# A change to a kernel

A Trainium2 kernel in raw Bass. Each change is traced through the code before it is run; then its result is given, and at the end why.

## The inputs

From the reference program:

~~~python
D_MODEL = 1024
BATCH = 1
SEQ = 512
DEPTH = 1
D_MIX = D_MODEL
DN_WIDTH = D_MIX // 2
DN_HEAD_K = 128
DN_HEAD_V = 128
DN_HEADS = DN_WIDTH // DN_HEAD_V
CONV_WIDTH = 4
CHUNK = 64
DF_WIDTH = D_MIX - DN_WIDTH
DF_HEAD_QK = 64
DF_HEAD_V = 2 * DF_HEAD_QK
DF_HEADS = DF_WIDTH // DF_HEAD_V
Q_BLOCK = 128
EPS = 1e-6
DN_QK = DN_HEADS * DN_HEAD_K
DN_V = DN_HEADS * DN_HEAD_V
DF_QK = DF_HEADS * 2 * DF_HEAD_QK
DF_V = DF_HEADS * DF_HEAD_V
COL_SIZES = (DN_QK, DN_QK, DN_V, DN_V, DN_HEADS, DN_HEADS, DF_QK, DF_QK, DF_V, DF_V)
IN_COLS = sum(COL_SIZES)
COL_OFFSETS = tuple(int(o) for o in np.cumsum(COL_SIZES)[:-1])
N_META = 16
D_FF = 2816
RET_HEADS = 4
RET_DK = 256
RET_DV = 512
RET_CHUNK = 128
ATT_HEADS = 8
ATT_DH = 128
IDX_HEADS = 8
IDX_DH = 64
TOPK_MAX = 256
DSA_QBLOCK = 32
ROPE_THETA = 10000.0
RET_QK = RET_HEADS * RET_DK
RET_V = RET_HEADS * RET_DV
ATT_W = ATT_HEADS * ATT_DH
IDX_Q = IDX_HEADS * IDX_DH
D_IN = sum(IN_SPLITS)
_drawn_inputs = setup_inputs
def setup_inputs(seed=0):
    out = dict(first_inputs(seed))
    for name, value in second_inputs(seed + 1).items():
        if name != "x":
            out[name + "_2"] = value
    return out
def setup_inputs(seed=0):
    import zlib
    import numpy as np
    out = dict(_drawn_inputs(seed))
    spreads = {}
    factors = {'q_gain': 2.765,
     'k_gain': 3.041,
     'lambda_q1': 8.0,
     'lambda_k1': 8.0,
     'lambda_k2': 21.64,
     'df_out_gain': 2.93,
     'ffn1_norm_2': 5.893,
     'mix_norm_2': 4.23,
     'ffn2_norm_2': 7.811,
     'final_norm_2': 8.269,
     'lambda_q2': 3.98}
    for name, (base, spread) in spreads.items():
        noise = np.random.default_rng([zlib.crc32(name.encode()), seed]).standard_normal(out[name].shape)
        drawn = base * np.exp(spread * noise) if base else spread * noise
        out[name] = __import__('jax').numpy.asarray(drawn.astype(out[name].dtype))
    for name, factor in factors.items():
        out[name] = (out[name] * factor).astype(out[name].dtype)
    return out
~~~

## The kernel

This version passes the check below. Parts that the changes do not touch are left out, as marked.

~~~python
from contextlib import ExitStack
import numpy as np
import concourse.bass as bass
from concourse import mybir
F32 = mybir.dt.float32
F32R = mybir.dt.float32r
ALU = mybir.AluOpType
ACT = mybir.ActivationFunctionType
AX = mybir.AxisListType
P = 128
D = 1024
KD = D // P
T = 512
M = 16
TT = M + T
HALF = TT // 2
TQ = slice(M, TT)
NQ = T // P
EPS = 1e-6
LN_EXP = "natural_log_exp_and_others"
NEG = -1.0e30
DN_WORK = "decay qg attn n inv_t inv join join_b y kdec kbg u".split()
DN_H = 4
LAMBDA_INIT = 0.8 - 0.6 * 1.0
DF_H = 4
DF_STEPS = DF_H * NQ
CH = 64
D_FF = 2816
KF = D_FF // P
RET_H = 4
RET_DK = 256
RET_WIDTHS = [T - max(kt * P - M, 0) for kt in range(NQ)]
ROPE_THETA = 10000.0
ATT_SCALE = 128 ** -0.5
IDX_SCALE = (64 ** -0.5) * (8 ** -0.5)
TAKEN = -3.0e38
ATT_H = 8
K_TOP = 128
SLOTS = 4
RING = 4
LO_PIECES = 4
SQUARES_BEFORE_LAST = 1 + 3 * 2 * KD + RET_H * 8
OUT_PARTS = [(0, 2), (2, 4), (4, KD - 1), (KD - 1, KD)]
def results():
# ... lines 45 to 57 left out
    def aside():
        nonlocal point
        for key in aside_results(point):
            add(key, 4 if key == ("dv", 1) else 1 if key in ASIDE_DENSE else 0)
        point += 1
# ... lines 63 to 125 left out
    for j in range(KD):
        add(("ao", j), 1)
    for hd in range(RET_H):
        for j in range(1 if hd else 0, 2):
# ... lines 130 to 154 left out
def ffn_results(add, i):
    for f in range(KF):
        add(("gate", i, f), 1)
        if f == 0:
            add(("norm", 2 * i - 1))
        add(("up", i, f), 1)
    for d in range(KD):
        if (i, d) == (2, KD - 1):
            add(("down", i, "first half"))
            add(("norm", 4))
        add(("down", i, d), 3)
FIRST = [("qkv", j) for j in range(8)] + [("ab",)] + [("qkv", j) for j in range(8, 12)]
TURN_GATES = 9
def norms_after(at):
    return (2 * (at - 8), 2 * (at - 8) + 1) if 8 <= at < 12 else ()
POINTS = 18
ASIDE_DENSE = [("dqk", 0), ("dqk", 4), ("dv", 1)] + [("dqk", j + c) for j in range(1, 4) for c in (0, 4)] + \
    [("dz", j) for j in range(4)] + [("z", j) for j in range(4)]
DF_SLOTS = [POINTS * n + p for n, ps in ((1, range(8, 18, 2)), (2, range(2, 18, 2)), (3, range(2, 14, 2))) for p in ps]
FIRST_POINT = -1
DEAL = [4] + \
# ... lines 176 to 180 left out
LAST_POINT = FIRST_POINT + len(DEAL)
assert len(DF_SLOTS) == DF_STEPS + 3 and DF_SLOTS[-1] < POINTS * NQ <= LAST_POINT
def aside_units():
    return [(key, u) for key in ASIDE_DENSE for u in range(32 if key[0] == "dv" else 8)]
def dense_points():
    units, points = aside_units(), []
    for p, count in enumerate(DEAL, FIRST_POINT):
        for _ in range(count):
            if points and units[len(points)][1] == 0:
                p = max(p, points[-1] + 1)
            points.append(max([p] + points[-1:]))
    assert len(points) == len(units)
    return points
ASIDE_UNITS = aside_units()
DENSE_POINTS = dense_points()
def dense_done(key):
    return max(p for p, unit in zip(DENSE_POINTS, ASIDE_UNITS) if unit[0] == key)
def aside_blocks(p):
    ends = [at for at, (key, u) in zip(DENSE_POINTS, ASIDE_UNITS) if u % 8 == 7]
    return sum(at < p for at in ends)
for _j in range(4):
    assert dense_done(("dqk", 4 + _j)) + 5 < DF_SLOTS[NQ * _j]
assert dense_done(("dv", 1)) + 1 < DF_SLOTS[0] and max(DENSE_POINTS) < LAST_POINT
HO_POINT = {**{n: POINTS * (n + 1) + 2 for n in range(NQ - 1)}, **{4 + j: DF_SLOTS[NQ * j + 6] + 2 for j in range(4)}}
LATE_HEADS = [3]
SILU_POINT = {63 + j: j for j in range(4)}
HEADS_OUT = [4, 5, 6, 7, 0, 1, 2, 3]
def norm_point(i):
    p = dense_done(("dqk", i)) + 1
    return p + 1 if (p + 1) % POINTS == POINTS - 1 else p
def norm_at(p, stage):
    return [i for i in range(8) if norm_point(i) + stage == p]
def df_at(slot, late):
    s = DF_SLOTS.index(slot) - late
    return s if 0 <= s < DF_STEPS else None
def aside_results(p):
    keys = [k for key in ASIDE_DENSE if dense_done(key) == p for k in ([("dv", 0), key] if key[0] == "dv" else [key])]
    keys += [("hn", 8 + i) for i in norm_at(p, 1)]
    keys += [("ho", i) for i, first in HO_POINT.items() if first + 1 == p]
    if p in DF_SLOTS:
        for name, late in (("S", 0), ("PT", 2), ("PV", 3)):
            s = df_at(p, late)
            if s is not None:
                keys.append((name, s // NQ, s % NQ))
    return keys
IX_STEPS = (NQ - 1) * 4
ATT_STEPS = ATT_H * NQ
PAIR_STEPS = 2 * NQ
TOP_ROUNDS = K_TOP // 8
TOP_EARLY = range(4, IX_STEPS)
TOP_LATE = {0: 1, 1: 1, 2: 1, 3: 1, 4: 2, 5: 1}
GATES_EARLY = 5
OUT_EARLY = 2
HEADS_EARLY = ATT_H - 2
def att_step(s):
    pair, r = divmod(s, PAIR_STEPS)
    return pair, r % 2, r // 2
def att_head(s):
    pair, j, _ = att_step(s)
    return 2 * pair + j
def projection_keys(g):
    if g == ATT_H // 2:
        return [(("ga", j), 1) for j in range(GATES_EARLY, KD)]
    return [((name, g, j), 1) for j in range(2) for name in ("ak", "aq")] + [(("av", g, 0), 0), (("av", g, 1), 2)]
def projection_units(g):
    units = []
    for key, _ in projection_keys(g):
        if key[0] == "av":
            units += [(key, n, k, 1) for n in (range(NQ) if key[2] == 0 else [NQ]) for k in range(KD)]
        else:
            units += [(key, None, k, 2) for k in range(KD)]
    if g == ATT_H // 2:
        units += [(("ao", j), None, k, 2) for j in range(OUT_EARLY) for k in range(HEADS_EARLY)]
    return units
def beside(s):
    units = projection_units(0)
    return units[0:4] if s < 0 else units[4 + 2 * s:6 + 2 * s] if s < IX_STEPS else units[4 + 2 * s:]
def done_beside(s):
    units, keys = beside(s), dict(projection_keys(0))
    last = {u[0]: u for u in projection_units(0)}
    return [(u[0], keys[u[0]]) for u in units if u == last[u[0]]]
def fill_places():
    units, complete = {}, {}
    for g in range(ATT_H // 2):
        todo = projection_units(g + 1)
        cost, places, before = sum(u[3] for u in todo), 2 * PAIR_STEPS, 0
        for u in todo:
            at = 2 * PAIR_STEPS * g + before * places // cost
            units.setdefault(at, []).append(u)
            before += u[3]
            if u[0][0] != "ao" and (u is todo[-1] or todo[todo.index(u) + 1][0] != u[0]):
                complete.setdefault(at, []).append(u[0])
    return units, complete
FILL, FILLED = fill_places()
def filled(at):
    return [(key, dict(projection_keys(key[1] if key[0] != "ga" else ATT_H // 2))[key]) for key in FILLED.get(at, [])]
RESULTS = results()
ROTATED = [k for k, _ in RESULTS if k[0] in ("ik", "iq", "aq", "ak")]
PLACE = {}
FREE = {}
_bank, _count, _main, _delta, _first = {}, {}, 1, 0, 0
for _key, _ in RESULTS:
    if _key[0] in ("sm", "gcb", "N0", "A0", "U0", "Z", "Tt", "dU", "kt", "vt", "u", "wT", "wS", "o", "dS") or \
            _key[0] == "hn" or _key[0] == "ho" and _key[1] in HO_POINT:
        _p = (5 + _delta % 3, 1)
        _delta += 1
    elif _key in ASIDE_DENSE:
        _p = {("dv", 1): (2, 2), ("dqk", 4): (0, 1)}.get(_key, (4, 1))
    elif _key in [("ho", i) for i in LATE_HEADS]:
        _p = (6 + LATE_HEADS.index(_key[1]), 1)
    elif _key[0] == "wo":
        _p = ([0, 1, 2, 3, 5, 7, 4, 6][_key[1]], 1)
    elif _key[0] in ("qkv", "ab", "ab_t"):
        _p = (_first % 4, 1)
        _first += 1
    elif _key == ("norm", 0):
        _p = (6, 1)
        _main += 1
    elif _key[0] == "S" or _key == ("dv", 0):
        _p = (0, 2)
    elif _key[0] in ("aq", "ak", "av", "AS", "AP", "AV") or _key[0] == "ga" and _key[1] >= GATES_EARLY:
        _p = {"aq": (2, 1), "ak": (0, 2), "AV": (3, 1), "AS": (4, 2), "AP": (6, 2),
              "av": ((0, 2), (2, 1))[_key[-1] % 2], "ga": ((0, 1), (2, 1), (1, 1))[_key[-1] % GATES_EARLY % 3]}[_key[0]]
    elif _key[0] == "is":
        _p = (4 + 2 * (_key[2] % 2), 2)
    elif _key[0] == "ga":
        _p = (4 + _key[1] % 4, 1)
    elif _key[0] == "ao" and _key[1] < OUT_EARLY:
        _p = (2 * _key[1], 1)
    elif _key[0] == "iq":
        _p = ([4, 0, 2, 3][_key[1]], 1)
    elif _key == ("iw_t",):
        _p = (5, 1)
    elif _key[0] == "lam":
        _p = (3, 1)
    elif _key[0] in ("PT", "PV"):
        _p = (2 + (_key[0] == "PV"), 1)
    else:
        _p = (2 * (_main % SLOTS), 2)
        _main += 1
    _count[_p] = _count.get(_p, 0) + 1
    PLACE[_key] = (*_p, _count[_p])
    FREE[_key] = sorted({_bank[b] for b in range(_p[0], _p[0] + _p[1]) if b in _bank}, key=str)
    for b in range(_p[0], _p[0] + _p[1]):
        _bank[b] = _key
BLOCK = {}
READY = {}
_b = _g = _s = 0
for _key, _n in RESULTS:
    BLOCK[_key] = _b
    _b += _n
    if _n:
        READY[_key] = ("used", _b)
    elif _key[0] in ("dv", "rv"):
        READY[_key] = ("used", _b + 4)
    elif _key[0] in ("hn", "ho"):
        _s += 1
        READY[_key] = ("summed", _s)
    else:
        _g += 1
        READY[_key] = ("result", _g)
BLOCKS = _b
BLOCKS_PADDED = -(-BLOCKS // RING) * RING
CONST = {}
def constants():
    i = np.arange(P)
    s, c = i[:, None], i[None, :]
    same = (s // CH) == (c // CH)
    parts = {
        "ident": s == c,
        "ones": s == s + 0 * c,
        "ones64": (s // 64) == (c // 64),
        "tri": same & (s <= c),
        "suffix": same & (s > c),
    }
    for l in range(6):
        w = 2 ** l
        parts[f"join{l}"] = (s // (2 * w) == c // (2 * w)) & (s % (2 * w) >= w) & (c % (2 * w) < w)
    causal = np.zeros((P, T), np.float32)
    causal[:, T - P:] = np.where(c > s, np.float32(NEG), np.float32(0))
    parts = {"ident": parts.pop("ident"), "ones": parts.pop("ones"), "causal": causal, **parts}
    out, at = [], 0
    for name, m in parts.items():
        CONST[name] = (at, at + m.shape[1])
        at += m.shape[1]
        out.append(np.broadcast_to(m, (P, m.shape[1])).astype(np.float32))
    return np.ascontiguousarray(np.concatenate(out, 1))
N_CONST = constants().shape[1]
CAUSAL = CONST["causal"][0]
N_KEPT = CONST["causal"][1]
def rotations():
    pos = np.arange(TT, dtype=np.float32)
    def table(d, copies, signed):
        inv = np.float32(ROPE_THETA) ** (-np.arange(0, d, 2, dtype=np.float32) / np.float32(d))
        angle = (pos[:, None] * inv[None, :].astype(np.float32)).astype(np.float32).T
        cos, sin = np.cos(angle), np.sin(angle)
        cos = np.concatenate([cos] * copies)
        sin = np.concatenate([sin * (-1 if signed and k % 2 == 0 else 1) for k in range(copies)])
        return [cos, sin]
    t = table(128, 2, True) + table(64, 4, True) + table(256, 1, False)
    return np.ascontiguousarray(np.stack(t).transpose(1, 0, 2).astype(np.float32))
def retention_decay():
    out = np.zeros((P, RET_H, TT), np.float64)
    k, q = np.arange(P)[:, None], np.arange(TT)[None, :]
    for hd in range(RET_H):
        log_g = float(np.log1p(-np.float32(2.0 ** (-5.0 - hd))))
        out[:, hd] = np.where(q >= k, np.exp(log_g * np.maximum(q - k, 0)), 0.0)
    return (out * RET_DK ** -0.5).astype(np.float32)
SMALL = {}
_at = 0
for _name, _w in (("norm_gain", 8), ("conv", 48), ("dn_gain", 1), ("q_gain", 1), ("k_gain", 1), ("df_gain", 1),
                  ("a_log", 4), ("dt_bias", 4), ("lq1", 1), ("lk1", 1), ("lq2", 1), ("lk2", 1),
                  ("f1_gain", 8), ("mix_gain", 8), ("f2_gain", 8), ("final_gain", 8)):
    SMALL[_name] = (_at, _at + _w)
    _at += _w
N_SMALL = _at
class Own:
    def __init__(self, engine, sem):
        self.engine, self.sem, self.count, self.last = engine, sem, 0, None
    def own(self, ins):
        self.count += 1
        ins.then_inc(self.sem, 1)
        self.last = (self.sem, self.count)
    def sig(self, ins, sem, value):
        ins.then_inc(sem, 1)
        self.last = (sem, value)
    def sync(self):
        self.engine.wait_ge(*self.last)
def build(nc, w_dram, x_dram, meta_dram, const_dram, small_dram, rot_dram, dec_dram, out_dram):
    with ExitStack() as ctx:
        def sb(name, shape, dt=F32, scope=ctx):
            return scope.enter_context(nc.sbuf_tensor(name, shape, dt))
        def sem(name):
            return ctx.enter_context(nc.semaphore(name))
        w_raw = [sb(f"w_raw{i}", [P, 1024]) for i in range(RING)]
        w_hi = [sb(f"w_hi{i}", [P, 1024], F32R) for i in range(RING)]
        w_lo = [sb(f"w_lo{i}", [P, 1024], F32R) for i in range(RING)]
        h = sb("h", [P, KD, TT])
        const = sb("const", [P, N_KEPT])
# ... lines 420 to 424 left out
        psum = [ctx.enter_context(nc.psum_tensor(f"slot{i}", [P, 1024], F32)) for i in range(SLOTS)]
# ... lines 426 to 578 left out
        def ret_scores(buffer, kt):
            at = sum(RET_WIDTHS[:kt])
            return buffer[:, at:at + RET_WIDTHS[kt]]
        rs0, squares0 = dsz[:, 0, :], [dqk[:, k, :] for k in range(KD)]
        def halves(ap):
            return ap.rearrange("p (a c) -> p a c", a=2)
        def ps_all(key):
            return halves(slot(key)[:])[:, :, 0:HALF]
        def evac_in(key, g):
            s_, v = evac_at(key)
            return s_, v + g
        def K(name):
            a, b = CONST[name]
            return const[:, a:b] if b <= N_KEPT else const1[:, a - N_KEPT:b - N_KEPT]
        def sml(name, j=0, w=1):
            a = SMALL[name][0] + j
            return small[:, a:a + w]
        def wait_result(eng, key):
            kind, value = READY[key]
            eng.wait_ge({"used": s_used, "summed": s_sqd, "result": s_res}[kind], value)
        def evac_at(key):
            bank, n, count = PLACE[key]
            return s_evac[bank, n], count
        def wait_evac(eng, key):
            eng.wait_ge(*evac_at(key))
        def slot(key):
            bank, n, _ = PLACE[key]
            return psum[bank // 2][:, bank % 2 * 512:(bank % 2 + n) * 512]
# ... lines 607 to 609 left out
        def heads(ap):
            return ap.rearrange("p (h c) -> p h c", h=4)
        DNV = ["gB", "dt", "T", "Ns0", "qg", "Ns1", "Ns2", "Ns3", "Ns4"]
# ... lines 613 to 631 left out
        def _(act):
            A = Own(act, s_a)
            made = {"w": 0, "sq": 0, "rs": 0, "x": 0, "table": None}
            def w_split(upto):
                while made["w"] < min(upto + 1, BLOCKS_PADDED):
                    b = made["w"]
                    act.wait_ge(s_raw[b % RING], 16 * (b // RING + 1))
                    if b >= RING:
                        act.wait_ge(s_used, b - RING + 1)
                    nc.scalar.activation(w_hi[b % RING][:], w_raw[b % RING][:], ACT.Copy).then_inc(s_hi, 1)
                    made["w"] += 1
            def ahead(key, blocks=1):
                w_split(BLOCK[key] + blocks - 1 + RING - 1)
            def squares(srcs):
                for src in srcs:
                    q = made["sq"]
                    if q >= KD + 2:
                        act.wait_ge(s_sqd, q - KD - 1)
                    w = src.shape[-1]
                    nc.scalar.activation(square[q % 2][:, 0:w], src, ACT.Square).then_inc(s_sq, 1)
                    made["sq"] += 1
            def squares_chunk(n):
                q = made["sq"]
                act.wait_ge(s_sqd, q - KD - 1)
                nc.scalar.activation(heads(square[q % 2][:, 0:T]), qkv[:, 0:4, n * P:n * P + P], ACT.Square).then_inc(s_sq, 1)
                made["sq"] += 1
# ... lines 658 to 674 left out
            def x_high(n, k0=0, c0=0, dst=x_hi):
                for k in range(k0, k0 + n):
                    m = made["x"]
                    act.wait_ge(s_xt, m + 1)
                    o = dst[:, k, c0:TT] if dst is x_hi else dst[:, k, :]
                    A.sig(nc.scalar.activation(o, xt[m % 2][:, c0:TT], ACT.Copy), s_xhi, m + 1)
                    made["x"] += 1
            def copy_out(key, dst, func=ACT.Copy, w=T):
                wait_result(act, key)
                src = slot(key)[:, 0:w] if w != TT else ps_all(key)
                A.sig(nc.scalar.activation(halves(dst) if w == TT else dst, src, func), *evac_at(key))
# ... lines 686 to 691 left out
                def w_next(b, g, per):
                    b += RING - 1
                    act.wait_ge(s_raw[b % RING], g * (16 * per // RING) + 16 * (b // RING + 1))
                    act.wait_ge(s_used, g * per + (b - RING + 1))
                    nc.scalar.activation(w_hi[b % RING][:], w_raw[b % RING][:], ACT.Copy).then_inc(s_hi, 1)
                made["table"] = None
                def pair(g, first):
                    for j in range(2):
                        gk = ("gate", i, first + j)
                        w_next(b0 + 2 * (first + j), g, 4)
                        s_, v = evac_in(gk, g)
                        act.wait_ge(s_, v)
                        nc.scalar.activation(square[j][:, 0:width], square[j][:, 0:width], ACT.Silu).then_inc(s_fsilu, 1)
                        w_next(b0 + 2 * (first + j) + 1, g, 4)
                        act.wait_ge(s_xt, g * 2 + (m0 + first + j + 1))
                        nc.scalar.activation(f_hi[:, g * 2 + (first + j), c0:TT], xt[j][:, c0:TT], ACT.Copy).then_inc(s_xhi, 1)
# ... lines 708 to 782 left out
            def dsig(ins):
                da[0] += 1
                A.sig(ins, s_da, da[0])
# ... lines 786 to 806 left out
            def norms(p):
# ... lines 808 to 812 left out
                for i, first in HO_POINT.items():
                    if p == first and i < 4:
                        A.sync()
                        squares_chunk(i)
                    elif p == first:
                        wait_evac(act, ("PV", i - 4, NQ - 1))
                        squares([dqk[:, i - 4, :]])
                    elif p == first + 2:
                        rsqrt(("ho", i), 1.0 / P, T)
                if p in SILU_POINT:
# ... lines 823 to 926 left out
            def pack(at):
                for c, part in ((0, x2_hi), (16, x2_hi), (32, x2_lo)):
                    nc.scalar.activation(xm[:, :, c:c + 16], part[:, :, at:at + 16], ACT.Copy).then_inc(s_xm, 1)
            def projected(key, blocks):
                name, g = key[0], key[1]
                if name in ("aq", "ak"):
                    rotate(key, 64, T if name == "aq" else TT)
                elif key == ("av", g, 0):
                    copy_out(key, av[g % 2][:].rearrange("p a c -> p (a c)"), w=2 * T)
                elif key == ("av", g, 1):
                    act.wait_ge(s_zero, 1)
                    wait_result(act, key)
# ... lines 939 to 993 left out
            for j in range(KD):
                ahead(("ao", j))
            def sigmoid(key, i):
                if i >= 2:
                    act.wait_ge(s_gate, i - 1)
                wait_result(act, key)
                A.sig(nc.scalar.activation(square[i % 2][:, 0:T], slot(key)[:, 0:T], ACT.Sigmoid), *evac_at(key))
            wait_evac(act, ("ao", KD - 1))
            act.dma_start(rt_rot[:], rot_dram[:, 4:6]).then_inc(s_rtt, 16)
            for hd in range(RET_H):
# ... lines 1004 to 1006 left out
                for j in range(1 if hd else 0, 4):
                    key = ("rq", hd, j) if j < 2 else ("rk", hd, j - 2)
                    ahead(key)
                    if j % 2 == 0 and (hd or j):
                        act.wait_ge(s_rotd, (2 * hd + j // 2))
                    dst = square[j % 2][:, 0:T] if j < 2 else square[j % 2][:]
# ... lines 1013 to 1076 left out
        def _(dve):
            V = Own(dve, s_v)
# ... lines 1079 to 1082 left out
                def low(m, k):
                    dve.wait_ge(s_xhi, m + 1)
                    V.sig(nc.vector.tensor_tensor(lo[:, k, d0:], xt[m % 2][:, c0:TT],
                                                  hi[:, k, d0:].bitcast(F32), ALU.subtract), s_xlo, m + 1)
# ... lines 1087 to 1095 left out
            def model_norm(gain, c0):
                r = made["rs"]
                dve.wait_ge(s_rs, r + 1)
                split([lambda dst, m, k=k: V.sig(nc.vector.scalar_tensor_tensor(
                    dst, h[:, k, c0:TT], sml(gain, k), rs[r % 2][:, 0:TT - c0], ALU.mult, ALU.mult), s_xt, m + 1)
                    for k in range(KD)], c0)
                V.sync()
                dve.sem_inc(s_rsd, 1)
                made["rs"] += 1
            def few(name, key, scale, dst):
                wait_result(dve, key)
                V.sync()
                V.sig(nc.vector.tensor_tensor(dst[0:8, 0:T], slot(key)[0:8, 0:T], scale[0:8], ALU.mult), s_few, {"ab": 1, "iw": 2}[name])
                if name == "ab":
                    V.sync()
                    dve.sem_inc(evac_at(key)[0], 1)
# ... lines 1112 to 1126 left out
            def normed(k):
                m = made["x"]
                if m >= 2:
                    V.sync()
                V.sig(nc.vector.scalar_tensor_tensor(xt[m % 2][:, M:TT], h[:, k, TQ], sml("norm_gain", k), rs0, ALU.mult, ALU.mult),
                      s_xt, m + 1)
                made["x"] += 1
            def normed_low(k):
                dve.wait_ge(s_xhi, k + 1)
                V.sig(nc.vector.tensor_tensor(x_lo[:, k, M:TT], xt[k % 2][:, M:TT], x_hi[:, k, M:TT].bitcast(F32), ALU.subtract),
                      s_xlo, k + 1)
# ... lines 1138 to 1186 left out
            def gates():
                dve.wait_ge(s_da, 1)
                V.own(nc.vector.memset(g_chunk[:], 0.0))
                V.own(nc.vector.tensor_tensor(tB[:], tB[:], tA[:], ALU.add))
                V.own(nc.vector.tensor_scalar(beta[:], beta[:], 1.0, None, ALU.add))
                V.sync()
                V.own(nc.vector.reciprocal(beta[:], beta[:]))
                V.own(nc.vector.scalar_tensor_tensor(g[:], tB[:], -1.0, nea[:].unsqueeze(1).broadcast_to([P, NQ, 4]), ALU.mult, ALU.mult))
                V.sync()
                V.own(nc.vector.tensor_copy(g_chunk[0:CH, 0], g[0:CH]))
                V.sig(nc.vector.tensor_copy(g_chunk[CH:P, 1], g[CH:P]), s_dn, 1)
# ... lines 1198 to 1215 left out
            def dsig(ins, name, n):
                dn[0] += 1
                assert dn[0] == dnv(name, n), (name, n)
                V.sig(ins, s_dn, dn[0])
            def per_token(ap):
                return ap.unsqueeze(2).broadcast_to([P, 4, P])
            def per_head(name):
                return K(name).unsqueeze(1).broadcast_to([P, 4, P])
            point = [FIRST_POINT]
            def head_scaled(i, dst):
                r = made["rs"]
                dve.wait_ge(s_rs, r + 1)
                V.sig(nc.vector.scalar_tensor_tensor(dst, dqk[:, i - 4, :], sml("df_gain"), rs[r % 2][:, 0:T], ALU.mult, ALU.mult),
                      s_rsd, r + 1)
                made["rs"] += 1
            def chunk_scaled(n):
                r = made["rs"]
                dve.wait_ge(s_rs, r + 1)
                o = qkv[:, 0:4, n * P:n * P + P]
                V.sig(nc.vector.scalar_tensor_tensor(o, o, sml("dn_gain"), heads(rs[r % 2][:, 0:T]), ALU.mult, ALU.mult), s_rsd, r + 1)
                made["rs"] += 1
            def aside():
# ... lines 1238 to 1241 left out
                for i, first in HO_POINT.items():
                    if p == first + 3 and i < 4:
                        chunk_scaled(i)
                    elif p == first + 3:
                        head_scaled(i, dqk[:, i - 4, :])
                if p - 1 not in DF_SLOTS:
# ... lines 1248 to 1281 left out
            def spread(n):
                dsig(nc.vector.tensor_copy(gB[:], per_token(sm[:, 0, n, :])), "gB", n)
# ... lines 1284 to 1288 left out
            for n in range(NQ):
# ... lines 1290 to 1325 left out
                for l in range(5):
# ... lines 1327 to 1338 left out
                    if l == 0:
# ... lines 1340 to 1344 left out
                        V.sig(nc.vector.tensor_tensor(kbg[:], heads(slot(("kt", n))[:, 0:T]), per_token(cb[:, n, :]), ALU.mult), *evac_at(("kt", n)))
                    elif l == 1:
                        wait_result(dve, ("vt", n))
                        V.sig(nc.vector.tensor_tensor(vb[:], heads(slot(("vt", n))[:, 0:T]), per_token(beta[:, n, :]), ALU.mult), *evac_at(("vt", n)))
# ... lines 1349 to 1354 left out
                for c in range(2):
# ... lines 1356 to 1361 left out
                    last = i == 2 * NQ - 1
                    if i and not last:
                        V.own(nc.vector.tensor_tensor(Sd[:], old[:], per_token(esm[:, 2 + c, n, :]), ALU.mult))
                        V.sync()
# ... lines 1366 to 1380 left out
                def maker(dst, m):
                    src = qkv[:, i, :] if i < 4 else dqk[:, i - 4, :] if i in HO_POINT else dst
                    if i == 0:
                        chunk_scaled(3)
                        V.sync()
                    if i < 4:
                        dve.wait_ge(s_silu, 8 + 2 + i)
                    z = sz[:, :, i, :] if i < 4 else dsz[:, i - 4, :]
                    if i < 4:
                        src, dst = (x.rearrange("p (a t) -> p a t", a=2) for x in (src, dst))
                    V.sig(nc.vector.scalar_tensor_tensor(dst, src, 1.0 if i < 4 else 1.0 - LAMBDA_INIT, z, ALU.mult, ALU.mult), s_xt, m + 1)
# ... lines 1392 to 1395 left out
            def x_low(j, c0):
                m = made["x"] - 1
                dve.wait_ge(s_xhi, m + 1)
                V.sig(nc.vector.tensor_tensor(x_lo[:, j, c0:TT], xt[m % 2][:, c0:TT], x_hi[:, j, c0:TT].bitcast(F32), ALU.subtract), s_xlo, m + 1)
# ... lines 1400 to 1489 left out
                def out_part(a, i):
                    k0, k1 = OUT_PARTS[i]
                    part = h[:, k0:k1, M + a * 256:M + a * 256 + 256]
                    norm = rs[0][:, a * 256:a * 256 + 256]
                    if i == 0:
                        dve.wait_ge(s_rs, r + a + 1)
                    if k1 == KD:
                        ins = nc.vector.scalar_tensor_tensor(part[:, 0, :], part[:, 0, :], sml("final_gain", k0), norm, ALU.mult, ALU.mult)
                    else:
                        ins = nc.vector.tensor_tensor(part, part, norm.unsqueeze(1).broadcast_to([P, k1 - k0, 256]), ALU.mult)
                    V.sig(ins, s_y, len(OUT_PARTS) * a + i + 1)
# ... lines 1501 to 1554 left out
            def projected(key):
                if key[0] == "av" and key[2] == 1:
                    g = key[1]
                    dve.wait_ge(s_avm, g + 1)
                    V.sig(nc.vector.tensor_tensor(avm[g % 2][0:M, :], slot(key)[0:M, 0:2 * P], avm[g % 2][0:M, :], ALU.add), *evac_at(key))
                if key[0] in ("aq", "ak"):
                    name, g, j = key
                    rotated(key, at_rot, (aq if name == "aq" else ak)[g % 2][:, j, :], T if name == "aq" else TT)
            def top(ns):
                V.sync()
                for n in ns:
                    V.own(nc.vector.max(top8[:, n - 1, :], score[n - 1][:, 0:(n + 1) * P]))
                V.sync()
                for n in ns:
                    w = (n + 1) * P
                    V.own(nc.vector.match_replace(score[n - 1][:, 0:w], top8[:, n - 1, :], score[n - 1][:, 0:w], TAKEN))
            def admit(n):
                w = (n + 1) * P
                V.sync()
                V.own(nc.vector.tensor_scalar(score[n - 1][:, 0:w], score[n - 1][:, 0:w], TAKEN, NEG, ALU.not_equal, ALU.mult))
                V.sync()
                V.own(nc.vector.tensor_tensor(bias[n][:, M:M + w], score[n - 1][:, 0:w], K("causal")[:, T - w:T], ALU.add))
# ... lines 1577 to 1650 left out
            for j in range(KD):
                key = ("ao", j)
                wait_result(dve, key)
                V.sig(nc.vector.tensor_tensor(ya[j], slot(key)[:, 0:T], ya[j], ALU.mult), *evac_at(key))
# ... lines 1655 to 1684 left out
                def score_low(kt):
                    dve.wait_ge(s_rsthi, NQ * hd + kt + 1)
                    V.sig(nc.vector.tensor_tensor(ret_scores(rst_lo, kt), xt[kt % 2][:, 0:RET_WIDTHS[kt]], ret_scores(rst_hi, kt).bitcast(F32),
                                                  ALU.subtract), s_rstlo, NQ * hd + kt + 1)
# ... lines 1689 to 1715 left out
                def ret_out(d):
                    def maker(dst, m):
                        r = made["rs"]
                        if d == 0:
                            dve.wait_ge(s_rs, r + 1)
                        src = ret_y[:, d, :]
                        if d == 3:
                            wait_evac(dve, ("rg", hd, 3))
                            V.own(nc.vector.tensor_tensor(src, src, rg[3], ALU.mult))
                            V.sync()
                        V.sig(nc.vector.tensor_tensor(dst, src, rs[r % 2][:, 0:T], ALU.mult), s_xt, m + 1)
                    return maker
# ... lines 1728 to 1738 left out
            def merge(j):
                def maker(dst, m):
                    wait_evac(dve, ("gr", j))
                    V.sync()
                    V.sig(nc.vector.tensor_tensor(yr[:, j, :], yr[:, j, :], square[j % 2][:, 0:T], ALU.mult), s_gate, j + 1)
                    V.sync()
                    V.sig(nc.vector.tensor_tensor(dst, yr[:, j, :], ya[j], ALU.add), s_xt, m + 1)
                return maker
# ... lines 1747 to 1751 left out
        def _(pe):
            done = {"sq": 0, "acc": 0}
            def begin(key):
                for last in FREE[key]:
                    wait_evac(pe, last)
                return slot(key)
            def mm(out, lhsT, rhs, start, stop):
                return nc.tensor.matmul(out, lhsT, rhs, start=start, stop=stop)
            def mm3(out, a, b, start, stop):
                mm(out, a[0], b[0], start, False)
                mm(out, a[1], b[0], False, False)
                return mm(out, a[0], b[1], False, stop)
# ... lines 1764 to 1776 left out
            def total(key, n, w):
                ps = begin(key)
                done["acc"] += 2 * n
                pe.wait_ge(s_acc, done["acc"])
                if w == T:
                    m = mm(ps[:, 0:T], K("ones"), square[1][:, 0:T], True, True)
                else:
                    for a in range(2):
                        m = mm(ps[:, a * 512:a * 512 + HALF], K("ones"), square[1][:, a * HALF:a * HALF + HALF], True, True)
                m.then_inc(s_res, 1)
            def dense(key, parts, x=(x_hi, x_lo), made_before=None, order=range(KD), made=s_xlo):
                ps = begin(key)
                b = BLOCK[key]
                if b:
                    pe.wait_ge(s_lo, LO_PIECES * (b + 1))
                w = (w_hi[b % RING], w_lo[b % RING])
                for i, k in enumerate(order):
                    if made_before is not None:
                        pe.wait_ge(made, made_before + i + 1)
                    if b == 0:
                        pe.wait_ge(s_lo, k * LO_PIECES // KD + 1)
                    for o0, c0, c1 in parts:
                        m = mm3(ps[:, o0:o0 + c1 - c0], (w[0][:, k * P:k * P + P], w[1][:, k * P:k * P + P]),
                                (x[0][:, k, c0:c1], x[1][:, k, c0:c1]), i == 0, i == KD - 1)
                m.then_inc(s_used, 1)
            SEQ = [(0, M, TT)]
            ALL = [(0, 0, HALF), (512, HALF, TT)]
            unscaled = (mixed_hi, mixed_lo)
            def few_t(name, count, src):
                pe.wait_ge(s_few, count)
                ps = begin((name + "_t",))
                for n in range(NQ):
                    m = nc.tensor.transpose(ps[:, n * 8:n * 8 + 8], src[0:8, n * P:n * P + P], const[0:8, 0:8])
                m.then_inc(s_res, 1)
# ... lines 1811 to 1826 left out
            def four(key, f):
                ps = begin(key)
                for hd in range(4):
                    m = f(ps[:, hd * P:hd * P + P], hd)
                m.then_inc(s_res, 1)
# ... lines 1832 to 1893 left out
            for n in range(NQ):
# ... lines 1895 to 1904 left out
                for l in range(5):
# ... lines 1906 to 1915 left out
                    if l == 0:
                        four(("kt", n), lambda o, hd: nc.tensor.transpose(o, qkv[:, 4 + hd, tok], K("ident")))
                    elif l == 1:
                        four(("vt", n), lambda o, hd: nc.tensor.transpose(o, qkv[:, 8 + hd, tok], K("ident")))
                    aside()
# ... lines 1921 to 1970 left out
            def ffn(i, parts):
# ... lines 1972 to 1998 left out
                def down(j, g, key, parts, used=True, beside=None):
# ... lines 2000 to 2004 left out
                    for q in range(3):
                        if q == 1 and beside:
                            beside()
                        b = b1 + 3 * j + q
                        pe.wait_ge(s_lo, g * (12 * LO_PIECES) + LO_PIECES * (b + 1))
                        for kk in range(min(8, KF - 8 * q)):
                            k = 8 * q + kk
                            if j == 0 and k >= KF - 2:
                                pe.wait_ge(s_xlo, xlo[0] - (KF - 1 - k))
                            w = (w_hi[b % RING][:, kk * P:kk * P + P], w_lo[b % RING][:, kk * P:kk * P + P])
# ... lines 2015 to 2027 left out
                def half_sum(a, last):
                    ps = begin(("norm", 4 + a)) if not last else slot(("norm", 4 + a))
                    pe.wait_ge(s_acc, SQUARES_BEFORE_LAST + 2 * (KD - 1) + (a + 1 if last else 0))
                    m = mm(ps[:, 0:256], K("ones"), square[0 if last else 1][:, a * 256:a * 256 + 256], not last, last)
                    if last:
                        m.then_inc(s_res, 1)
                def beside():
                    half_sum(0, False)
                    half_sum(1, False)
                    half_sum(0, True)
# ... lines 2038 to 2040 left out
            def few_rows(out, k, w):
                low = lambda: mm(out[0:M], xm[:, k, 0:M], w[1], False, False)
                if k == KD - 1:
                    low()
                m = mm(out[0:48], xm[:, k, :], w[0], k == 0, k == KD - 1)
                return m if k == KD - 1 else low()
# ... lines 2047 to 2060 left out
                        m = few_rows(sl[2][:, 0:512], k, (w[0][:, ww], w[1][:, ww]))
                    m.then_inc(s_used, 1)
            xlo = [16]
            ffn(1, ALL)
            dense(("ik",), SEQ, made_before=KD, made=s_ulo)
            total(("norm", 2), KD, TT)
            for j in range(4):
                dense(("iq", j), SEQ)
                if j == 0:
                    few_t("iw", 2, bias[3][:, M:TT])
            xlo[0] += KD
            def att_out(j, first, last):
                key, b = ("ao", j), BLOCK[("ao", j)]
                if first == 0:
                    begin(key)
                    pe.wait_ge(s_lo, LO_PIECES * (b + 1))
                w = (w_hi[b % RING], w_lo[b % RING])
                for k in range(first, last):
                    wait_evac(pe, ("AV", max(s for s in range(ATT_STEPS) if att_head(s) == k)))
                    m = mm3(slot(key)[:, 0:T], (w[0][:, k * P:k * P + P], w[1][:, k * P:k * P + P]),
                            (att_hi[:, k, :], att_lo[:, k, :]), k == 0, k == KD - 1)
                if last == KD:
                    m.then_inc(s_used, 1)
            def unit(key, n, k, _):
                if key[0] == "ao":
                    att_out(key[1], k, k + 1)
                    return
                if key[0] != "av":
                    b = BLOCK[key]
                    if key == ("ak", 0, 0):
                        pe.wait_ge(s_xlo, xlo[0] - KD + k + 1)
                    if k == 0:
                        begin(key)
                        pe.wait_ge(s_lo, LO_PIECES * (b + 1))
                    w = (w_hi[b % RING][:, k * P:k * P + P], w_lo[b % RING][:, k * P:k * P + P])
                    for o, c0, c1 in (ALL if key[0] == "ak" else SEQ):
                        m = mm3(slot(key)[:, o:o + c1 - c0], w, (x2_hi[:, k, c0:c1], x2_lo[:, k, c0:c1]), k == 0, k == KD - 1)
                    if k == KD - 1:
                        m.then_inc(s_used, 1)
                    return
                if k == 0 and n % NQ == 0:
                    begin(key)
                b = BLOCK[("av", key[1], 1)] + k // 4
                if n == 0:
                    pe.wait_ge(s_lo, LO_PIECES * (b + 1))
                a = slice(k % 4 * 256, k % 4 * 256 + 256)
                if n == NQ:
                    pe.wait_ge(s_xm, 3)
                    m = few_rows(slot(key)[:, 0:256], k, (w_hi[b % RING][:, a], w_lo[b % RING][:, a]))
                    if k % 4 == 3:
                        m.then_inc(s_used, 1)
                    return
                tk = slice(M + n * P, M + n * P + P)
                out = slot(key)[:, n * 256:n * 256 + 256]
                m = mm3(out, (x2_hi[:, k, tk], x2_lo[:, k, tk]), (w_hi[b % RING][:, a], w_lo[b % RING][:, a]), k == 0, k == KD - 1)
                if (n, k) == (NQ - 1, KD - 1):
                    m.then_inc(s_res, 1)
            for piece in beside(-1):
                unit(*piece)
            pe.wait_ge(s_ik, 1)
            for s in range(IX_STEPS):
                n, j = 1 + s // 4, s % 4
                wait_evac(pe, ("iq", j))
                ps = begin(("is", n, j))
                for a in range(2):
                    r = slice(64 * a, 64 * a + 64)
                    m = mm(ps[:, a * 512:a * 512 + (n + 1) * P], iq[r, j, n * P:n * P + P], ik[r, 0:(n + 1) * P], True, True)
                m.then_inc(s_res, 1)
                for piece in beside(s):
                    unit(*piece)
            for piece in beside(IX_STEPS):
                unit(*piece)
            for j in range(GATES_EARLY):
                dense(("ga", j), SEQ, (x2_hi, x2_lo))
            for s in range(ATT_STEPS + 2):
                if s < ATT_STEPS:
                    pair, j, n = att_step(s)
                    if n == 0:
                        wait_evac(pe, ("aq", pair, j))
                        wait_evac(pe, ("ak", pair, j))
                    w = M + (n + 1) * P
                    ps = begin(("AS", s))
                    for o, c0, c1 in (ALL if w == TT else [(0, 0, w)]):
                        m = mm(ps[:, o:o + c1 - c0], aq[pair % 2][:, j, n * P:n * P + P], ak[pair % 2][:, j, c0:c1], True, True)
                    m.then_inc(s_res, 1)
                for piece in FILL.get(2 * s, []):
                    unit(*piece)
                if 1 <= s <= ATT_STEPS:
                    e = s - 1
                    n, i = att_step(e)[2], e % 2
                    pe.wait_ge(s_afp, e + 1)
                    ps = begin(("AP", e))
                    nc.tensor.transpose(ps[0:M, 0:P], Ax[i][:, 0:M], K("ident"))
                    for kt in range(n + 1):
                        m = nc.tensor.transpose(ps[:, (kt + 1) * P:(kt + 2) * P], Ax[i][:, M + kt * P:M + kt * P + P], K("ident"))
                    m.then_inc(s_res, 1)
                for piece in FILL.get(2 * s + 1, []):
                    unit(*piece)
                if s >= 2:
                    e = s - 2
                    (pair, j, n), i = att_step(e), e % 2
                    if e % PAIR_STEPS == 0:
                        wait_evac(pe, ("av", pair, 0))
                        wait_evac(pe, ("av", pair, 1))
                    wait_evac(pe, ("AP", e))
                    ps = begin(("AV", e))
                    mm(ps[:, 0:P], avm[pair % 2][:, j * P:j * P + P], At[i][:, 0:P], True, False)
                    for kt in range(n + 1):
                        m = mm(ps[:, 0:P], av[pair % 2][:, kt, j * P:j * P + P], At[i][:, (kt + 1) * P:(kt + 2) * P], False, kt == n)
                    m.then_inc(s_res, 1)
            for j in range(KD):
                att_out(j, HEADS_EARLY if j < OUT_EARLY else 0, KD)
            for hd in range(RET_H):
                for j in range(1 if hd else 0, 2):
                    dense(("rq", hd, j), SEQ, (x2_hi, x2_lo))
                for j in range(2):
                    dense(("rk", hd, j), ALL, (x2_hi, x2_lo))
                wide([("rv", hd, i) for i in range(3)])
                dense(("rg", hd, 0), SEQ, (x2_hi, x2_lo))
                pe.wait_ge(s_rqklo, 4 * hd + 4)
                for kt in range(NQ + 1):
                    ps = begin(("rs", hd, kt))
                    keys = slice(kt * P, min(kt * P + P, TT))
                    q0 = max(kt * P - M, 0)
                    out = ps[0:keys.stop - keys.start, 0:T - q0]
                    for d in range(2):
                        m = mm3(out, (rqk_hi[:, 2 + d, keys], rqk_lo[:, 2 + d, keys]), (rqk_hi[:, d, q0:T], rqk_lo[:, d, q0:T]), d == 0, d == 1)
                    m.then_inc(s_res, 1)
                dense(("rg", hd, 1), SEQ, (x2_hi, x2_lo))
                for i in range(3):
                    wait_evac(pe, ("rv", hd, i))
                pe.wait_ge(s_rst, 5 * hd + 5)
                pe.wait_ge(s_rstlo, NQ * hd + NQ)
                for d in range(4):
                    ps = begin(("ry", hd, d))
                    for kt in range(NQ):
                        v = slice(d * P, d * P + P)
                        mm3(ps[:, T - RET_WIDTHS[kt]:T], (rv[:, kt, v], rv_lo[:, kt, v]), (ret_scores(rst_hi, kt), ret_scores(rst_lo, kt)),
                            kt == 0, False)
                    m = mm(ps[:, T - M:T], rvm[0:M, d * P:d * P + P], rstm[0:M, 0:M], False, True)
                    m.then_inc(s_res, 1)
                dense(("rg", hd, 2), SEQ, (x2_hi, x2_lo))
                total(("rn", hd), 4, T)
                dense(("rg", hd, 3), SEQ, (x2_hi, x2_lo))
                dense(("rq", hd + 1, 0) if hd + 1 < RET_H else ("gr", 0), SEQ, (x2_hi, x2_lo))
                for j in range(KD):
                    key = ("wr", hd, j)
                    ps = begin(key)
                    b = BLOCK[key]
                    pe.wait_ge(s_lo, LO_PIECES * (b + 1))
                    w = (w_hi[b % RING], w_lo[b % RING])
                    for k in range(4):
                        pe.wait_ge(s_xlo, xlo[0] + k + 1)
                        a = (j % 2) * 512 + k * P
                        m = mm3(ps[:, 0:T], (w[0][:, a:a + P], w[1][:, a:a + P]), (y_hi[:, k, :], y_lo[:, k, :]), k == 0, k == 3)
                    m.then_inc(s_used if j % 2 else s_res, 1)
                xlo[0] += 4
            for j in range(1, KD):
                dense(("gr", j), SEQ, (x2_hi, x2_lo))
            for j in range(KD):
                dense(("mx", j), [(0, 0, T)], x=(merged_hi, merged_lo), made_before=xlo[0] if j == 0 else None)
            xlo[0] += KD
            ffn(2, SEQ)
        @block.gpsimd
        def _(pool):
            with pool.Fori(0, BLOCKS_PADDED // RING) as i:
                for j in range(RING):
                    pool.wait_ge(s_hi, i * RING + (j + 1))
                    for p in range(LO_PIECES):
                        piece = slice(p * 1024 // LO_PIECES, (p + 1) * 1024 // LO_PIECES)
                        nc.gpsimd.tensor_tensor(w_lo[j][:, piece], w_raw[j][:, piece], w_hi[j][:, piece].bitcast(F32),
                                                ALU.subtract).then_inc(s_lo, 1)
def stream(inp):
    z = np.zeros
    w_in, w_out = inp["w_in"][0], inp["w_out"][0]
    blocks = []
    def cols(w):
        k = w.shape[0]
        w = w.reshape(k // P, P, w.shape[1]).transpose(1, 0, 2)
        blocks.append(np.ascontiguousarray(w.reshape(P, -1)))
    def wide(w):
        w = w.reshape(4, 2, P, 512).transpose(0, 2, 1, 3).reshape(4, P, 1024)
        blocks.extend(np.ascontiguousarray(w))
    o = np.cumsum([0, 512, 512, 512, 512, 4, 4, 512, 512, 512, 512])
    gates = z((D, P), np.float32)
    gates[:, 0:8] = w_in[:, o[4]:o[6]]
    for key in FIRST:
        cols(gates if key == ("ab",) else w_in[:, key[1] * P:key[1] * P + P])
    for name, j in ASIDE_DENSE:
        if name == "dv":
            wide(w_in[:, o[8]:o[9]])
        else:
            at = {"dqk": o[6], "dz": o[9], "z": o[3]}[name] + j * P
            cols(w_in[:, at:at + P])
    for j in range(8):
        cols(w_out[:, j * P:j * P + P])
    def ffn(i):
        gate, up, down = (inp[f"ffn{i}_w_{n}_2"][0] for n in ("gate", "up", "down"))
        for f in range(KF):
            cols(gate[:, f * P:f * P + P])
            cols(up[:, f * P:f * P + P])
        for d in range(KD):
            w = np.concatenate([down[:, d * P:d * P + P], z((24 * P - D_FF, P), np.float32)])
            for q in range(3):
                cols(w[q * 1024:q * 1024 + 1024])
    ffn(1)
    w2 = inp["w_in_2"][0]
    names = ("rq", "rk", "rv", "rg", "aq", "ak", "av", "iq", "ik", "iw", "gr", "ga")
    sizes = (1024, 1024, 2048, 2048, 1024, 1024, 1024, 512, 64, 8, 1024, 1024)
    start = dict(zip(names, np.cumsum([0, *sizes])))
    part = lambda name, c, n: w2[:, start[name] + c:start[name] + c + n]
    cols(np.concatenate([part("iw", 0, 8), z((D, 56), np.float32), part("ik", 0, 64)], 1))
    for j in range(4):
        cols(part("iq", j * P, P))
    for g in range(ATT_H // 2 + 1):
        if g < ATT_H // 2:
            for j in range(2):
                for name in ("ak", "aq"):
                    cols(part(name, g * 256 + j * P, P))
            w = part("av", g * 256, 256)
            blocks.extend(np.ascontiguousarray(w.reshape(2, 4, P, 256).transpose(0, 2, 1, 3).reshape(2, P, 1024)))
        if g in (0, ATT_H // 2):
# ... lines 2283 to 2286 left out
    for hd in range(RET_H):
        for name, j in (("rq", 0), ("rq", 1), ("rk", 0), ("rk", 1)):
            if not (hd and (name, j) == ("rq", 0)):
                cols(part(name, hd * 256 + j * P, P))
        wide(part("rv", hd * 512, 512))
# ... lines 2292 to 2309 left out
    def put(name, v):
        v = np.asarray(v)
        a[:v.shape[0], SMALL[name][0]:SMALL[name][0] + v.shape[1]] = v
# ... lines 2313 to 2328 left out
def kernel(**inputs):
# ... lines 2330 to 2343 left out
    args = [nc.dram_tensor(n, a.shape, F32, kind="ExternalInput").ap() for n, a in arrays.items()]
    out = nc.dram_tensor("out", (P, KD, T), F32, kind="ExternalOutput").ap()
# ... lines 2346 to 2350 left out
~~~

## The check

Each version is built for the chip and then run in the instruction-level simulator with its race detector on. The run must end, and the outputs must be finite and agree with the reference within bounds. A version can fail by a data race, a semaphore race, a deadlock, NaN or inf, wrong values, a read of memory that it has not written, or a refusal by the build. The simulator fills memory that was never written with NaN and refuses most reads of bytes that still belong to an earlier tile. The race detector takes semaphore waits and drains, with what follows from them, as order. Queue order serves between TensorE's matmuls and transposes, except in the row-tile case below; on another engine it does not order a compute instruction's write after an earlier compute instruction's read, whatever the distance. It also counts as data races, when nothing orders them, two engines on one PSUM bank and 32-partition quadrant, reads included; two matmuls from different row tiles of one tiling mode into one bank and quadrant; and two Pool instructions in which different Q7 cores both read or both write the same 16 partitions, the cores being counted from each operand's start partition. A wait on an engine's compute instruction covers its earlier compute instructions. Most reads of SBUF or PSUM bytes last written under another tensor's name are refused, padding included.

## Change 1, to the kernel above

~~~diff
--- before.py
+++ after.py
@@ -2168,8 +2168,9 @@
                     for kt in range(n + 1):
                         m = mm(ps[:, 0:P], av[pair % 2][:, kt, j * P:j * P + P], At[i][:, (kt + 1) * P:(kt + 2) * P], False, kt == n)
                     m.then_inc(s_res, 1)
+            att_out(OUT_EARLY, 0, HEADS_EARLY)
             for j in range(KD):
-                att_out(j, HEADS_EARLY if j < OUT_EARLY else 0, KD)
+                att_out(j, HEADS_EARLY if j <= OUT_EARLY else 0, KD)
             for hd in range(RET_H):
                 for j in range(1 if hd else 0, 2):
                     dense(("rq", hd, j), SEQ, (x2_hi, x2_lo))
~~~

### Trace

**Step 1. The diff.**
- Hunk line 1 adds `att_out(OUT_EARLY, 0, HEADS_EARLY)`, which is `att_out(2, 0, 6)`. It touches the PSUM place of ("ao", 2), its weight block in `w_hi`/`w_lo`, `att_hi`/`att_lo` for heads 0 to 5, and waits on `s_lo` and `s_evac`.
- Hunk line 2 changes `j < OUT_EARLY` to `j <= OUT_EARLY`, so j = 2 resumes at k = 6. PLACE, FREE, BLOCK and READY come from RESULTS and do not change.

**Step 2. New PE order.** Fill units have already issued ("ao", 0) and ("ao", 1) for k = 0..5, with no increment, since `if last == KD: m.then_inc(s_used, 1)` is not met. After the attention loop come ao2 k 0..5, then ao0 k 6..7, ao1 k 6..7, ao2 k 6..7, then ao3 k 0..7. Each j still covers k = 0..7 once, start is at k = 0 and stop at k = 7. The contraction is complete.

**Step 3. Is the weight block of ao2 available that early?** Let b0 = BLOCK[("ao", 0)]. ao2 uses block b0+2 and waits for `LO_PIECES * (b0 + 3)`. ACT's `w_split` for b0+2 needs s_used >= b0+2-4+1 = b0-1, so only blocks before ao0. `ahead(("ao", 0))` asks up to b0+3, needing s_used >= b0, which the ga blocks supply. Blocks b0, b0+1 and b0+2 occupy three different ring slots. The threshold `b - RING + 1` closes this; no cycle comes from the ring.

**Step 4. Are the heads ready?** For k = 0..5, `wait_evac(pe, ("AV", max(...)))` names the last step of each head. Head 5 belongs to pair 2, whose last steps are 22 and 23. The loop has issued all 32 steps, so these waits depend only on earlier PE work. This closes.

**Step 5. Which banks has ao2?** `begin(key)` is called at first == 0 and waits for every key in FREE. The branch `_key[0] == "ao" and _key[1] < OUT_EARLY` gives ao0 `(0, 1)` and ao1 `(2, 1)`. ao2 falls to the else branch, `(2 * (_main % SLOTS), 2)`. `_main` must be counted.
- It starts at 1; ("norm", 0) makes it 2.
- The first block's keys in printed code go to their own branches: qkv, ab, ab_t, lam, S, PT, PV, dv, the ASIDE_DENSE keys, hn, all ho through HO_POINT or LATE_HEADS, wo, and the delta names. None moves `_main`.
- `ffn_results(add, 1)`: 22 gate, 22 up, one norm and 8 down, which is 53. `_main` becomes 55.
- ("ik",) takes 55, banks 6 and 7. ("norm", 2) takes 56, banks 0 and 1. `_main` is 57.
- iq, iw_t, is, aq, ak, av, AS, AP, AV, ga, ao0 and ao1 have own branches.
- ao2 takes 57; 57 % 4 = 1, so banks 2 and 3.

Part of `results` is left out, so an unseen else-branch key could shift this. The printed PE keys show none. The hand-picked iq0 at bank 4 and iw_t at bank 5 also lie beside ik at 6-7 and norm 2 at 0-1.

**Step 6. What does begin(("ao", 2)) wait for?** In RESULTS, `for j in range(KD): add(("ao", j), 1)` puts ao1 before ao2. The latest holder of bank 2 is ao1. FREE[("ao", 2)] therefore contains ("ao", 1), and for bank 3 the last AV. The AV part closes, since that step is issued. The ao1 part is `wait_evac(pe, ("ao", 1))`, on `s_evac[2, 1]` at exactly ao1's count.

**Step 7. Who raises that count?** DVE's `V.sig(... slot(key)[:, 0:T] ..., *evac_at(key))` for ao1, after `wait_result(dve, key)`. READY[("ao", 1)] is ("used", b0+2), because its block count is 1. s_used reaches b0+2 only after `m.then_inc(s_used, 1)` in `att_out(1, 6, 8)`. That call stands behind the blocked wait in PE's own stream. DVE is stuck even earlier, at ao0, which needs s_used = b0+1 from `att_out(0, 6, 8)`, also behind the wait. No other engine increments s_used. The cycle is PE → DVE → PE.

**Step 8. Would another residue help?** Residue 0 gives banks 0-1 and the same cycle through ao0. Residues 2 or 3 would give banks 4-7, last held by AS and AP steps, and would not block. The count gives 1.

**Step 9. Weighing.** Arithmetic, ring and head readiness hold. The begin of ao2 moves before the completion of ao1, which holds bank 2, and the wait there can never be met on any schedule. No race comes earlier, since PE stops before writing. The forecast is a hang; the remaining doubt is the unseen part of `results`.

Verdict before the run: it deadlocks (chance of passing: 12 in 100).

### Result

The version deadlocked.

~~~text
DeadlockException: Deadlock detected!
simulate(): machine quiescent with 18 timeline(s) still parked — deadlock:
  core 0 I-10171: parked on SemWait { wait: SyncWait { sync_type: semaphore, id: 118, ant_name: Some("evac_bank2_1"), wait_mode: sem_ge_imm, wait_value: Some(35), wait_reg: None }, receive_overhead_ns: 12 }
  core 0 I-14233: parked on SemWait { wait: SyncWait { sync_type: semaphore, id: 111, ant_name: Some("w_hi_made"), wait_mode: sem_ge_reg, wait_value: None, wait_reg: Some("Pool_tmp_14230") }, receive_overhead_ns: 35 }
  core 0 I-14265: parked on SemWait { wait: SyncWait { sync_type: semaphore, id: 112, ant_name: Some("w_lo_made"), wait_mode: sem_ge_reg, wait_value: None, wait_reg: Some("SP_tmp_85") }, receive_overhead_ns: 0 }
  core 0 I-1519: parked on SemWait { wait: SyncWait { sync_type: semaphore, id: 113, ant_name: Some("w_block_used"), wait_mode: sem_ge_imm, wait_value: Some(147), wait_reg: None }, receive_overhead_ns: 8 }
  core 0 I-4143: parked on SemWait { wait: SyncWait { sync_type: semaphore, id: 113, ant_name: Some("w_block_used"), wait_mode: sem_ge_imm, wait_value: Some(147), wait_reg: None }, receive_overhead_ns: 7 }
[cut]
~~~

## Trying a fix

Steps 5 to 7 found it: the wait on "evac_bank2_1" for 35 is ("ao", 1)'s evacuation, and the two on "w_block_used" for 147 fit ACT and DVE behind ao0's unfinished block. The dump is cut. The early ao2 needs a bank outside ao0's and ao1's.

~~~diff
--- before.py
+++ after.py
@@ -308,4 +308,7 @@
     elif _key[0] == "ao" and _key[1] < OUT_EARLY:
         _p = (2 * _key[1], 1)
+    elif _key == ("ao", OUT_EARLY):
+        _p = (6, 1)
+        _main += 1
     elif _key[0] == "iq":
         _p = ([4, 0, 2, 3][_key[1]], 1)
~~~

Bank 6 was last held by the final AP, whose evacuation PE already awaits before the last AV, so ao2's begin depends on nothing behind it. Keeping `_main += 1` leaves every later place unchanged. The counts of `s_evac[6, 1]` and `s_evac[2, 2]` are recomputed in PLACE, and FREE makes ao4 wait for ao2. The remaining risk is a left-out holder of bank 6 or a fixed evacuation count, neither likely. Chance of passing: 91 in 100.

The patched version passed the check.

The run confirms that the early ao2 no longer waits for ao1; the patched version was not run on a chip. This cures the fault and keeps the change whole, with no line of PE's code edited. It gives up some freedom on bank 6: `begin(("ao", 4))` now also needs ao2's evacuation. The left-out holder and fixed count that the forecast feared did not show. The banks of later keys stay; their counts on `(2, 2)` drop by one.

## Why change 1 failed

The rule comes from the code: a wait cannot precede, in its own queue, the instruction that leads to its increment. In the kernel before the change, PE issued the closing matmuls of ao0 and ao1 before ao2's `begin`.

A chip would hang too (not run): the Trainium skill's page on debugging hangs lists unsatisfiable semaphore waits as a cause.

The trace in hindsight. Steps 5 to 7 decided it, and they hold: the count of `_main` is right, with 2 + 53 + ik + norm 2 reaching 57 for ao2. Step 5 rested partly on the left-out lines of `results`; the failing run settled that doubt, and the patched version, in which ao2 is the only key with other banks, passed.

To carry over. When an accumulation is started earlier among PE results whose banks come from a fixed order, compute its bank and last holder, and check that the holder's closing matmul is issued before the new `begin`.
